# A change to a kernel

A Trainium2 kernel in raw Bass. Each change is traced through the code before it is run; then its result is given, and at the end why.

## The inputs

From the reference program:

~~~python
D_MODEL = 1024
BATCH = 1
SEQ = 1024
DEPTH = 1
RWKV_HEAD = 64
D_RWKV = D_MODEL // 2
N_RWKV_HEADS = D_RWKV // RWKV_HEAD
DECAY_LORA = 64
AAA_LORA = 64
GATE_LORA = 160
LN_X_EPS = 64e-5
D_CONV = D_MODEL // 2
CONV_WIDTH = 3
N_MEM = 256
N_XHEADS = 4
XHEAD_DIM = D_MODEL // N_XHEADS
D_FF = 4 * D_MODEL
RMS_EPS = 1e-6
SPLITS = (D_RWKV, D_RWKV, D_RWKV, DECAY_LORA, AAA_LORA, GATE_LORA,
          D_CONV, D_CONV, D_CONV,
          D_MODEL, D_MODEL)
D_IN = sum(SPLITS)
RWKV_COLS = 3 * D_RWKV + DECAY_LORA + AAA_LORA + GATE_LORA
CHUNK = 64
SB_BLOCK = 128
EPS = 1e-6
DN_HEADS = 4
DN_DK = 128
DN_DV = 128
DN_CONV = 4
SB_HEADS = 8
SB_DH = 64
DN_WIDTH = DN_HEADS * DN_DV
SB_WIDTH = SB_HEADS * SB_DH
N_BRANCH = 2
A_QKV1 = 2 * DN_HEADS * DN_DK + DN_WIDTH
A_Z1 = A_QKV1 + DN_WIDTH
A_B1 = A_Z1 + DN_HEADS
A_A1 = A_B1 + DN_HEADS
B_QKV1 = A_A1 + 3 * SB_WIDTH
B_Z1 = B_QKV1 + SB_WIDTH
G1 = B_Z1 + N_BRANCH * D_MODEL
PROJ_WIDTH = G1
_drawn_inputs = setup_inputs
def setup_inputs(seed=0):
    out = dict(first_inputs(seed))
    for name, value in second_inputs(seed + 1).items():
        if name != "x":
            out[name + "_2"] = value
    return out
def setup_inputs(seed=0):
    import zlib
    import numpy as np
    out = dict(_drawn_inputs(seed))
    spreads = {}
    factors = {'b_gate': 8.0,
     'w_lora_w': 8.0,
     'a0': 5.452,
     'k_k': 3.851,
     'k_a': 3.616,
     'ln_x_w': 3.795,
     'ln_x_b': 8.0,
     'norm_xattn': 8.0,
     'norm_mem': 6.83,
     'norm_gain_2': 4.627,
     'b_gate_2': 8.0,
     'dn_out_gain_2': 8.0,
     'sb_q_gain_2': 8.0,
     'sb_k_gain_2': 8.0}
    for name, (base, spread) in spreads.items():
        noise = np.random.default_rng([zlib.crc32(name.encode()), seed]).standard_normal(out[name].shape)
        drawn = base * np.exp(spread * noise) if base else spread * noise
        out[name] = __import__('jax').numpy.asarray(drawn.astype(out[name].dtype))
    for name, factor in factors.items():
        out[name] = (out[name] * factor).astype(out[name].dtype)
    return out
~~~

## The kernel

This version passes the check below. Parts that the changes do not touch are left out, as marked.

~~~python
from contextlib import ExitStack
import concourse.bass as bass
from concourse import mybir
F32 = mybir.dt.float32
F32R = mybir.dt.float32r
ALU = mybir.AluOpType
ACT = mybir.ActivationFunctionType
AX_X = mybir.AxisListType.X
P = 128
SEQ = 1024
HALF = 512
D = 1024
# ... lines 13 to 30 left out
def wait(eng, sem, value):
    if not (isinstance(value, int) and value <= 0):
        eng.wait_ge(sem, value)
# ... lines 34 to 42 left out
    def wait(self, eng, value=None):
        wait(eng, self.sem, self.total + self.shift if value is None else value)
def rolled(eng, n, body, *steps):
    starts = [s.total for s in steps]
    body(0)
    if n > 1:
# ... lines 49 to 53 left out
        assert [s.total - a for s, a in zip(steps, starts)] == per, "turns count alike"
# ... lines 55 to 61 left out
    def __init__(self, core, sources, turns, shift=0):
        self.core, self.sources, self.turns, self.shift = core, sources, turns, shift
# ... lines 64 to 135 left out
    def multiply_early(self, pe, parts, hi, lo, before, banks=None):
# ... lines 137 to 174 left out
    def subtract(self, eng, beside=None):
# ... lines 176 to 293 left out
    c.w_raw = sb("w_raw", [P, 3, KT, P])
# ... lines 295 to 312 left out
    c.ps = ctx.enter_context(nc.psum_tensor("ps", [P, 8, HALF], F32))
# ... lines 314 to 414 left out
        for k in range(4):
            self.fetch(sp, k)
    def split_row(self, pool, k):
        c = self.c
        pool.wait_ge(self.loaded[k % 2], 16 * (k // 2 + 1))
        pool.tensor_tensor(self.hi[k], self.raw[k % 2], c.ones[:, 0:1].broadcast_to([P, D]), ALU.mult).then_inc(self.rounded, 1)
        pool.wait_ge(self.rounded, k + 1)
        pool.tensor_tensor(self.lo[k], self.raw[k % 2], self.hi[k].bitcast(F32), ALU.subtract).then_inc(self.split, 1)
    def split_some(self, pool, n):
        c, end = self.c, self.merged.t0 + self.merged.total
        for k in range(n):
            pool.wait_ge(c.tile_done, end - n + k + 1)
            self.split_row(pool, k)
        self.split_row(pool, n)
    def products(self, pe, half, k, t):
        c = self.c
        cut = slice(half * HALF, (half + 1) * HALF)
        for a, w in ((c.h_hi, self.hi), (c.h_lo, self.hi), (c.h_hi, self.lo)):
            last = pe.matmul(c.ps[:, t], a[:, k, t * P:(t + 1) * P], w[k][:, cut], start=k == 0 and a is c.h_hi and w is self.hi,
                             stop=k == KT - 1 and w is self.lo, skip_group_check=True)
        return last
    def multiply_early(self, pe, parts, hi, lo, before, banks):
        for k in range(2):
            before(k)
            pe.wait_ge(self.split, k + 1)
            for t in range(TILES):
                if k == 0 and t == TILES // 2:
                    banks(True)
                self.products(pe, 0, k, t)
    def run(self, out):
        c = self.c
        with c.nc.Block() as block:
            @block.sync
            def _(sp):
                def part(src, half, t):
                    return src[t * P:(t + 1) * P, half * HALF:(half + 1) * HALF]
                def load_x(half, t):
                    wait(sp, self.stored[t], 16 * half)
                    sp.dma_start(self.out[t][:], part(c.scratch["x_turned"], half, t)).then_inc(self.x_in[t], 16)
                def store(half, t):
                    sp.wait_ge(self.taken, half * TILES + t + 1)
                    sp.dma_start(part(out[0], half, t), self.out[t][:]).then_inc(self.stored[t], 16)
                for k in range(4, KT):
                    self.fetch(sp, k)
                    for t in (2 * k - 8, 2 * k - 7):
                        load_x(0, t)
                for t in range(TILES):
                    store(0, t)
                for t in range(TILES):
                    load_x(1, t)
                for t in range(TILES):
                    store(1, t)
                for t in range(TILES):
                    sp.wait_ge(self.stored[t], 32)
            @block.gpsimd
            def _(pool):
                for k in range(3, KT):
                    self.split_row(pool, k)
            @block.tensor
            def _(pe):
                for k in range(2, KT):
                    pe.wait_ge(self.split, k + 1)
                    for t in range(TILES):
                        last = self.products(pe, 0, k, t)
                        if k == KT - 1:
                            last.then_inc(self.done, 1)
                for t in range(TILES):
                    pe.wait_ge(self.taken, t + 1)
                    for k in range(KT):
                        last = self.products(pe, 1, k, t)
                    last.then_inc(self.done, 1)
            @block.vector
            def _(dve):
                for n in range(2 * TILES):
                    t = n % TILES
                    dve.wait_ge(self.done, n + 1)
                    dve.wait_ge(self.x_in[t], 16 * (n // TILES + 1))
                    dve.tensor_tensor(self.out[t][:], self.out[t][:], c.ps[:, t], ALU.add).then_inc(self.taken, 1)
RAW, RING = 3, 5
HK = KT // 2
# ... lines 495 to 503 stand in the diff
        self.down = d["w_down"][0].rearrange("(k p) n -> p k n", p=P)
        slots = [(c.nc.alloc_sbuf_tensor_at(f"op_hi{s}", [P, HK, P], F32R, offset=c.w_base + 4096 * s),
                  c.nc.alloc_sbuf_tensor_at(f"op_lo{s}", [P, HK, P], F32R, offset=c.w_base + 4096 * s + 2048)) for s in range(RING)]
        self.slots = slots
        self.sums = [c.nc.alloc_sbuf_tensor_at(f"op_sum{s}", [P, HK, P], F32, offset=c.w_base + 4096 * s + 2048) for s in range(RING)]
        self.loaded = [c.sem(f"op_loaded{s}") for s in range(RAW)]
        self.rounded, self.pooled, self.used = (c.sem(f"op_{n}") for n in ("rounded", "pooled", "used"))
        self.units, self.total = KT + 8 * GROUPS, 2 * KT + self.GROUP_OPS * GROUPS
    def pair_op(self, g, q):
        return 2 * KT + self.GROUP_OPS * g + self.PAIR_OPS * q
    def down_op(self, g, n):
        return self.pair_op(g, 2) + n
    def pair_pool(self, g, q):
        return 2 * KT + 30 * g + 11 * q
    def down_pool(self, g, n):
        return self.pair_pool(g, 2) + n
    def hi(self, o):
        return self.slots[(o + 1) % RING][0]
    def lo(self, o):
        return self.slots[(o + 1) % RING][1]
    def sum(self, o):
        return self.sums[(o + 1) % RING][:]
    def place(self, o):
        if o < 2 * KT:
            return "plain", o // 2, o % 2, o + 1
        g, m = divmod(o - 2 * KT, self.GROUP_OPS)
        if m >= 2 * self.PAIR_OPS:
            n = m - 2 * self.PAIR_OPS
            return "down", KT + 8 * g + 4 + n // 2, n % 2, self.down_pool(g, n) + 1
        q, m = divmod(m, self.PAIR_OPS)
        return "pair", KT + 8 * g + 2 * q, m, self.pair_pool(g, q)
    def ready(self, o):
        kind, unit, m, count = self.place(o)
        return count + self.LO[m] if kind == "pair" else count
    def raw(self, unit, half):
        return self.c.w_raw[:, unit % RAW, half * HK:(half + 1) * HK]
    def raw_down(self, unit, half):
        whole = self.c.w_raw[:, unit % RAW].rearrange("p k n -> p (k n)").rearrange("p (k n) -> p k n", k=HK)
        return whole[:, :, half * P:(half + 1) * P]
    def released(self, unit):
        if unit < KT:
            return 2 * unit + 2
        g, m = divmod(unit - KT, 8)
        if m >= 4:
            return self.down_pool(g, 2 * (m - 4) + 1) + 1
        return self.pair_pool(g, m // 2) + (self.LO6 if m % 2 else self.SUM5)
    def fetch(self, sp, unit):
        c = self.c
        if unit >= RAW:
            sp.wait_ge(self.pooled, self.released(unit - RAW))
        into, sem = c.w_raw[:, unit % RAW], self.loaded[unit % RAW]
        if unit < KT:
            sp.dma_start(into, self.xo(unit)).then_inc(sem, 16)
            return
        g, m = divmod(unit - KT, 8)
        if m < 4:
            sp.dma_start(into, self.up(4 * g + m)).then_inc(sem, 16)
        else:
            part = self.down[:, HK * g:HK * (g + 1), 2 * P * (m - 4):2 * P * (m - 3)]
            sp.dma_start(into.rearrange("p k n -> p (k n)").rearrange("p (k n) -> p k n", k=HK), part).then_inc(sem, 16)
    def load_first(self, sp):
        for unit in range(RAW):
            self.fetch(sp, unit)
    def wait_loaded(self, eng, unit):
        eng.wait_ge(self.loaded[unit % RAW], 16 * (unit // RAW + 1))
    def source(self, o):
        kind, unit, m, count = self.place(o)
        if kind == "plain":
            return unit, self.raw(unit, m)
        if kind == "down":
            return unit, self.raw_down(unit, m)
        if m in self.SUMS:
            return None, self.sum(o)
        return unit + (m == 6), self.raw(unit + (m == 6), 0 if m == 0 else 1)
    def round(self, act, o):
        if o >= self.total:
            return
        kind, unit, m, count = self.place(o)
        wait(act, self.used, o - RING + 1)
        at_unit, src = self.source(o)
        if at_unit is None:
            act.wait_ge(self.pooled, count + self.SUMS[m])
        else:
            self.wait_loaded(act, at_unit)
        act.copy(self.hi(o)[:], src).then_inc(self.rounded, 1)
    def round_pool(self, pool, o):
        at_unit, src = self.source(o)
        self.wait_loaded(pool, at_unit)
        pool.tensor_tensor(self.hi(o)[:], src, self.c.ones[:].unsqueeze(1).broadcast_to([P, HK, P]), ALU.mult).then_inc(self.rounded, 1)
    def rest(self, pool, o):
        at_unit, src = self.source(o)
        pool.wait_ge(self.rounded, o + 1)
        pool.tensor_tensor(self.lo(o)[:], src, self.hi(o)[:].bitcast(F32), ALU.subtract).then_inc(self.pooled, 1)
    def sum_into(self, pool, o, a, b, op, after):
        wait(pool, self.used, o - RING + 1)
        wait(pool, self.pooled, after)
        pool.tensor_tensor(self.sum(o), a, b, op).then_inc(self.pooled, 1)
    def split_first(self, pool):
        for o in range(RING):
            self.round_pool(pool, o)
            self.rest(pool, o)
# ... lines 605 to 621 stand in the diff
        w_hi, w_lo = self.hi(o), self.lo(o)
        for k in range(HK):
            if before:
                before(k)
            for w, a in ((w_hi, hi), (w_hi, lo), (w_lo, hi)):
                last = pe.matmul(out, w[:, k], a(k), start=start and k == 0 and w is w_hi and a is hi,
                                 stop=stop and k == HK - 1 and w is w_lo, skip_group_check=True)
        return last
    def plain_tile(self, pe, k, banks, hi, lo, before=None):
        ps = self.c.ps
        for half in range(2):
            o = 2 * k + half
            pe.wait_ge(self.pooled, self.ready(o))
            w_hi, w_lo = self.hi(o), self.lo(o)
            for j in range(HK):
                at_k = HK * half + j
                if before:
                    before(at_k)
                for w, a in ((w_hi, hi), (w_hi, lo), (w_lo, hi)):
                    for h, bank in enumerate(banks):
                        last = pe.matmul(ps[:, bank], w[:, j], a[:, at_k, h * HALF:(h + 1) * HALF],
                                         start=at_k == 0 and w is w_hi and a is hi, stop=at_k == KT - 1 and w is w_lo)
            last.then_inc(self.used, 1)
    def multiply_early(self, pe, parts, hi, lo, before, banks=None):
        self.plain_tile(pe, 0, range(2), hi, lo, before)
class MlpNorm(LateNorm):
    def __init__(self, c, aux):
        self.c, self.name = c, "norm_mlp"
        self.gain = lambda k: vec(c, "norm_mlp", k)
        self.factor = c.nc.alloc_sbuf_tensor_at("norm_mlp_factor", [P, SEQ], F32, offset=c.w_base + 4096 * RING)
        self.sq = [self.factor[:]]
        self.acc = [at(c, aux, "norm_mlp_acc", [P, SEQ])[:]]
        self.columns = at(c, aux + 4096, "norm_mlp_columns", [P, 2 * TILES])
        self.squared, self.added, self.totalled = (c.sem(f"norm_mlp_{n}") for n in ("squared", "added", "totalled"))
        self.columned, self.inverted, self.spread, self.kept = (
            c.sem(f"norm_mlp_{n}") for n in ("columned", "inverted", "spread", "kept"))
        self.bank = 7
    def pe_columns(self, pe):
        c = self.c
        pe.wait_ge(self.totalled, 1)
        for t in range(TILES):
            last = pe.matmul(c.ps[:, self.bank, 2 * t:2 * t + 2], self.acc[0][:, t * P:(t + 1) * P], c.ones[:, 0:2], start=True,
                             stop=True, skip_group_check=True)
        last.then_inc(self.columned, 1)
    def dve_invert(self, dve):
        dve.wait_ge(self.columned, 1)
        dve.tensor_scalar(self.columns[:], self.c.ps[:, self.bank, 0:2 * TILES], 1.0 / D, EPS, ALU.mult, ALU.add).then_inc(self.inverted, 1)
        dve.wait_ge(self.inverted, 1)
        dve.reciprocal(self.columns[:], self.columns[:]).then_inc(self.inverted, 1)
    def pe_spread(self, pe, h):
        c = self.c
        pe.wait_ge(self.inverted, 2)
        wait(pe, self.kept, h)
        for t in range(4):
            one = self.columns[:, 2 * (4 * h + t):2 * (4 * h + t) + 1].broadcast_to([P, P])
            last = pe.matmul(c.ps[:, self.bank, t * P:(t + 1) * P], one, c.ident[:], start=True, stop=True, skip_group_check=True)
        last.then_inc(self.spread, 1)
    def act_keep(self, act, h):
        act.wait_ge(self.spread, h + 1)
        act.copy(self.factor[:, h * HALF:(h + 1) * HALF], self.c.ps[:, self.bank]).then_inc(self.kept, 1)
def xo_mlp(c, s, src, late):
    nc, ps = c.nc, c.ps
    br_hi, br_lo = src
    half = [slice(0, HALF), slice(HALF, SEQ)]
    hid_hi, hid_lo = (at(c, BRANCH + 16384 * n, f"hid_{name}", [P, HK, SEQ], F32R) for n, name in enumerate(("hi", "lo")))
    rectified = at(c, BRANCH + 16384, "hid_rectified", [P, HK, SEQ])
    t3, t4 = ([at(c, 16384 * n + 8192 * m, f"mlp_t{n + 3}{'hl'[m]}", [P, HK, HALF], F32R) for m in range(2)] for n in range(2))
    t2 = [at(c, 2 * BRANCH + 8192 * m, f"mlp_t2{'hl'[m]}", [P, HK, HALF], F32R) for m in range(2)]
    norm = MlpNorm(c, 2 * BRANCH + 16384)
    kept_fifth = at(c, 2 * BRANCH + 16384, "mlp_fifth", [P, HALF])
    assert c.aux_base + 32 + 2 * BRANCH + 16384 + 4096 + 8 * TILES <= 229376
    gain = norm.gain
    A, B, C, DD, E = range(5)
    added, diffed, zed, formed = (c.sem(f"xo_{n}") for n in ("added", "diffed", "zed", "formed"))
    h_rounded, h_split, t_rounded, t_split = (c.sem(f"mlp_{n}") for n in ("h_rounded", "h_split", "t_rounded", "t_split"))
    xcopied, xadded = c.sem("mlp_xcopied"), c.sem("mlp_xadded")
    evicted, hid_rounded, hid_ready = c.sem("hid_evicted"), c.sem("hid_rounded"), c.sem("hid_ready")
    half_done, down_free = c.sem("down_half_done"), c.sem("down_free")
    def fifth(p):
        return kept_fifth[:] if p else rectified[:, HK - 1, half[1]]
    b11 = [lambda k, buf=buf: buf[:, k, half[0]] for buf in (c.h_hi, c.h_lo)]
    t1 = [lambda k, buf=buf: buf[:, k, half[1]] for buf in (c.h_hi, c.h_lo)]
    b21 = [lambda k, buf=buf: buf[:, HK + k, half[0]] for buf in (c.h_hi, c.h_lo)]
    b22 = [lambda k, buf=buf: buf[:, HK + k, half[1]] for buf in (c.h_hi, c.h_lo)]
    t2_at, t3_at, t4_at = ([lambda k, buf=buf: buf[:, k] for buf in t] for t in (t2, t3, t4))
    def down_halves(n):
        return (1, 0) if n == 0 else (0, 1)
    def bank_of(g, n, place):
        return 5 + (16 * g + 2 * n + place) % 3
    late.begin()
    late.weights.begin()
    with nc.Block() as block:
        @block.sync
        def _(sp):
            for unit in range(RAW, s.units):
                s.fetch(sp, unit)
            for u in range(2):
                sp.wait_ge(s.pooled, s.released(s.units - RAW + u))
                late.weights.fetch(sp, u, 0)
        @block.gpsimd
        def _(pool):
            for o in range(RING, 2 * KT):
                s.rest(pool, o)
            for g in range(GROUPS):
                for q in range(2):
                    s.pool_pair(pool, g, q)
                for n in range(KT):
                    s.rest(pool, s.down_op(g, n))
            for u in range(2):
                pool.wait_ge(s.used, s.total - 2 + u)
                late.weights.split_tile(pool, 0, u)
            late.weights.ahead = 2
        @block.tensor
        def _(pe):
            for k in range(1, KT):
                wait(pe, added, k - 1)
                s.plain_tile(pe, k, (2 * (k % 2), 2 * (k % 2) + 1), br_hi, br_lo)
            def pair(g, q):
                p, o = 2 * g + q, s.pair_op(g, q)
                def after_split(sem, first):
                    return (lambda k: pe.wait_ge(sem, first + k + 1)) if p == 0 else None
                if p:
                    pe.wait_ge(hid_ready, 4 * p - 3)
                else:
                    pe.wait_ge(added, KT - 1)
                s.product(pe, o, ps[:, A], *b11, before=after_split(h_split, 0)).then_inc(s.used, 1)
# ... lines 748 to 755 stand in the diff
                s.product(pe, o + 4, ps[:, B], *t3_at, start=False, before=after_split(t_split, 2 * HK)).then_inc(s.used, 1)
                if p == 0:
                    norm.pe_spread(pe, 0)
                s.product(pe, o + 5, ps[:, C], *b22, start=False).then_inc(s.used, 1)
                if p == 0:
                    norm.pe_spread(pe, 1)
                pe.wait_ge(xcopied, 3 * p + 3)
                s.product(pe, o + 6, ps[:, DD], *t4_at, start=False, before=after_split(t_split, 3 * HK)).then_inc(s.used, 1)
            def down_first(g):
                o, done = s.down_op(g, 0), 8 * g
                pe.wait_ge(s.pooled, s.ready(o))
                for place in range(2):
                    wait(pe, down_free, 16 * g + place - 2)
                if g == 0:
                    pe.wait_ge(t_split, 4 * HK)
                    pe.wait_ge(norm.kept, 2)
                w_hi, w_lo = s.hi(o), s.lo(o)
                for k in range(HK):
                    for place, h in enumerate(down_halves(0)):
                        pe.wait_ge(hid_ready, done + (4, 4, 7 - h, 6 + 2 * (1 - h))[k] if k != 2 else done + (5, 7)[h])
                        for w, a in ((w_hi, hid_hi), (w_hi, hid_lo), (w_lo, hid_hi)):
                            last = pe.matmul(ps[:, bank_of(g, 0, place)], w[:, k], a[:, k, half[h]],
                                             start=k == 0 and w is w_hi and a is hid_hi, stop=k == HK - 1 and w is w_lo)
                        if k == HK - 1:
                            last.then_inc(s.used if place else half_done, 1)
            def down(g, n):
                o = s.down_op(g, n)
                for place, h in enumerate(down_halves(n)):
                    wait(pe, down_free, 16 * g + 2 * n + place - 2)
                    last = s.product(pe, o, ps[:, bank_of(g, n, place)], lambda k: hid_hi[:, k, half[h]], lambda k: hid_lo[:, k, half[h]])
                    last.then_inc(s.used if place else half_done, 1)
            for g in range(GROUPS):
                for q in range(2):
                    pair(g, q)
                down_first(g)
                for n in range(1, KT):
                    down(g, n)
            late.weights.multiply_early(pe, [([ps[:, 0], ps[:, 1]], range(KT))], *late.dst, lambda k: pe.wait_ge(late.split, k + 1))
        @block.scalar
        def _(act):
            def form_bank(k):
                return 6 + k % 2
            def scaled(k, bank):
                act.activation(ps[:, bank], c.x[:, k, half[1]], ACT.Copy, scale=gain(k)).then_inc(zed, 1)
            def round_t2(k):
                act.wait_ge(formed, k + 1)
                act.copy(t2[0][:, k], ps[:, form_bank(k)]).then_inc(t_rounded, 1)
            s.round(act, RING)
            for k in range(KT):
                if k:
                    s.round(act, 2 * k + 4)
                    s.round(act, 2 * k + 5)
                act.wait_ge(added, k + 1)
                if k < HK:
                    act.activation(c.h_hi[:, k, half[0]], c.x[:, k, half[0]], ACT.Copy, scale=gain(k)).then_inc(h_rounded, 1)
                    act.wait_ge(diffed, k + 1)
                    act.activation(c.h_hi[:, k, half[1]], ps[:, 4 + k % 2], ACT.Copy, scale=gain(k)).then_inc(t_rounded, 1)
                else:
                    wait(act, t_split, k - 1 if k >= HK + 2 else 0)
                    scaled(k, form_bank(k))
                    act.activation(c.h_hi[:, k], c.x[:, k], ACT.Copy, scale=gain(k)).then_inc(h_rounded, 1)
                    if k > HK:
                        round_t2(k - HK - 1)
                norm.square(act, k)
            round_t2(HK - 1)
            def seed_u(p):
                act.wait_ge(s.used, s.pair_op(p // 2, p % 2) + 1)
                wait(act, xadded, 2 * p)
                act.copy(ps[:, B], ps[:, A]).then_inc(xcopied, 1)
            def keep_fifth(p):
                act.wait_ge(s.used, s.pair_op(p // 2, p % 2) + 2)
                wait(act, xadded, 2 * p)
                act.copy(fifth(p), ps[:, E]).then_inc(xcopied, 1)
            def seed_last(p):
                act.wait_ge(s.used, s.pair_op(p // 2, p % 2) + 5)
                wait(act, hid_ready, 4 * p)
                act.copy(ps[:, DD], ps[:, B]).then_inc(xcopied, 1)
            def round_hidden(p, n, k, h, bank):
                act.wait_ge(evicted, 4 * p + n + 1)
                act.copy(hid_hi[:, 2 * (p % 2) + k, half[h]], ps[:, bank]).then_inc(hid_rounded, 1)
            def begin_third(k):
                wait(act, t_split, 2 * HK + k - 1 if k > 1 else k * (HK + 3))
                scaled(HK + k, 5 + k % 2)
            def begin_fourth(k):
                act.wait_ge(t_split, 2 * HK + k + 3 if k < 2 else 3 * HK + k - 1)
# ... lines 841 to 872 left out
            round_hidden(0, 0, 0, 0, A)
# ... lines 874 to 877 left out
            round_hidden(0, 3, 1, 0, DD)
            for g in range(GROUPS):
                for q in range(2):
                    p, o = 2 * g + q, s.pair_op(g, q)
                    if p == 0:
                        continue
                    seed_u(p)
                    s.round(act, o + 4)
                    keep_fifth(p)
                    s.round(act, o + 5)
                    s.round(act, o + 6)
                    round_hidden(p, 0, 0, 0, A)
                    s.round(act, o + 7)
                    seed_last(p)
                    s.round(act, o + 8)
                    round_hidden(p, 1, 1, 1, E)
                    s.round(act, o + 9)
                    round_hidden(p, 2, 0, 1, C)
                    s.round(act, o + 10)
                    round_hidden(p, 3, 1, 0, DD)
                for n in range(KT):
                    s.round(act, s.down_op(g, n) + 4)
                    if g == GROUPS - 1:
                        act.wait_ge(down_free, 16 * g + 2 * n + 2)
                        late.act(act, n)
        @block.vector
        def _(dve):
            v = c.v_steps
            def split_b(k):
                dve.wait_ge(h_rounded, k + 1)
                cut = half[0] if k < HK else slice(0, SEQ)
                dve.scalar_tensor_tensor(out=c.h_lo[:, k, cut], in0=c.x[:, k, cut], scalar=gain(k), in1=c.h_hi[:, k, cut].bitcast(F32),
                                         op0=ALU.mult, op1=ALU.subtract).then_inc(h_split, 1)
            def split_t1(k):
                dve.wait_ge(t_rounded, k + 1)
                dve.scalar_tensor_tensor(out=c.h_lo[:, k, half[1]], in0=ps[:, 4 + k % 2], scalar=gain(k),
                                         in1=c.h_hi[:, k, half[1]].bitcast(F32), op0=ALU.mult, op1=ALU.subtract).then_inc(t_split, 1)
            def less(k, h, bank):
                v.mark(dve.scalar_tensor_tensor(out=ps[:, bank], in0=c.x[:, k, half[h]], scalar=gain(k), in1=ps[:, bank],
                                                op0=ALU.mult, op1=ALU.subtract))
                v.wait(dve)
            def form_t2(k):
                dve.wait_ge(zed, k + 1)
                less(k, 1, 6 + k % 2)
                less(k, 0, 6 + k % 2)
                dve.sem_inc(formed, 1)
            def form_t3(k):
                dve.wait_ge(zed, HK + k + 1)
                less(k, 1, 5 + k % 2)
                dve.sem_inc(formed, 1)
            def form_t4(k):
                dve.wait_ge(zed, 2 * HK + k + 1)
                less(k, 1, 5 + k % 2)
                less(k, 0, 5 + k % 2)
                less(HK + k, 0, 5 + k % 2)
                dve.sem_inc(formed, 1)
            def split_t(t, n, k, bank):
                dve.wait_ge(t_rounded, HK * n + k + 1)
                dve.tensor_tensor(t[1][:, k], ps[:, bank], t[0][:, k].bitcast(F32), ALU.subtract).then_inc(t_split, 1)
            for k in range(KT):
                dve.wait_ge(s.used, 2 * k + 2)
                dve.tensor_tensor(c.x[:, k], c.x[:, k], ps[:, 2 * (k % 2):2 * (k % 2) + 2, :].rearrange("p b n -> p (b n)"),
                                  ALU.add).then_inc(added, 1)
                if k < HK:
                    dve.wait_ge(added, k + 1)
                    dve.tensor_tensor(ps[:, 4 + k % 2], c.x[:, k, half[1]], c.x[:, k, half[0]], ALU.subtract).then_inc(diffed, 1)
                if k:
                    split_b(k - 1)
                    if k <= HK:
                        split_t1(k - 1)
                    else:
                        form_t2(k - 1 - HK)
                        if k > HK + 1:
                            split_t(t2, 1, k - 2 - HK, 6 + k % 2)
                if k > 1:
                    norm.dve_add(dve, k - 1)
            form_t2(HK - 1)
            split_b(KT - 1)
            split_t(t2, 1, HK - 2, 6)
            split_t(t2, 1, HK - 1, 7)
# ... lines 958 to 964 stand in the diff
                o = s.pair_op(p // 2, p % 2)
                dve.wait_ge(s.used, o + 5)
                dve.wait_ge(xcopied, 3 * p + 3)
                dve.tensor_tensor(ps[:, E], ps[:, B], fifth(p), ALU.add).then_inc(xadded, 1)
            def evict(p, product, k, h, bank):
                dve.wait_ge(s.used, s.pair_op(p // 2, p % 2) + product + 1)
                r = rectified[:, 2 * (p % 2) + k, half[h]]
                v.mark(dve.scalar_tensor_tensor(out=r, in0=ps[:, bank], scalar=0.0, in1=norm.factor[:, half[h]], op0=ALU.max,
                                                op1=ALU.mult))
                v.wait(dve)
                dve.scalar_tensor_tensor(out=ps[:, bank], in0=ps[:, bank], scalar=0.0, in1=r, op0=ALU.max,
                                         op1=ALU.mult).then_inc(evicted, 1)
            def split_hidden(p, n, k, h, bank):
                at_k = 2 * (p % 2) + k
                dve.wait_ge(hid_rounded, 4 * p + n + 1)
                dve.tensor_tensor(hid_lo[:, at_k, half[h]], ps[:, bank], hid_hi[:, at_k, half[h]].bitcast(F32),
                                  ALU.subtract).then_inc(hid_ready, 1)
            form_t3(0)
            form_t3(1)
            split_t(t3, 2, 0, 5)
            form_t3(2)
            split_t(t3, 2, 1, 6)
            add_fifth(0)
            form_t3(3)
            split_t(t3, 2, 2, 5)
            norm.dve_invert(dve)
            split_t(t3, 2, 3, 6)
            form_t4(0)
            form_t4(1)
            split_t(t4, 3, 0, 5)
            form_t4(2)
            split_t(t4, 3, 1, 6)
            form_t4(3)
            split_t(t4, 3, 2, 5)
            split_t(t4, 3, 3, 6)
            dve.tensor_tensor(c.both_gains[:], c.vec[:, c.col["norm_final"]:c.col["norm_final"] + KT],
                              c.vec[:, c.col["norm_gain_2"]:c.col["norm_gain_2"] + KT], ALU.mult).then_inc(late.gains, 1)
            for g in range(GROUPS):
                for q in range(2):
# ... lines 1004 to 1012 stand in the diff
                    evict(p, 4, 1, 1, E)
                    evict(p, 5, 0, 1, C)
                    split_hidden(p, 1, 1, 1, E)
                    evict(p, 6, 1, 0, DD)
                    split_hidden(p, 2, 0, 1, C)
                    split_hidden(p, 3, 1, 0, DD)
                for n in range(KT):
                    for place, h in enumerate(down_halves(n)):
                        if place:
                            dve.wait_ge(s.used, s.down_op(g, n) + 1)
                        else:
                            dve.wait_ge(half_done, 8 * g + n + 1)
                        dve.tensor_tensor(c.x[:, n, half[h]], c.x[:, n, half[h]], ps[:, bank_of(g, n, place)], ALU.add).then_inc(down_free, 1)
                    if g == GROUPS - 1:
                        if n:
                            late.dve_rest(dve, n - 1)
                        if n > 1:
                            late.dve_add(dve, n - 1)
            late.dve_rest(dve, KT - 1)
            late.dve_total(dve)
N_HEADS = 8
HEAD = 64
D_RWKV = N_HEADS * HEAD
CT = D_RWKV // P
RWKV_COLS = 3 * D_RWKV + 288
DECAY = -0.6065306597126334
STORED = ["a_t", "r_t", "k_t", "b_t", "v_t", "bonus_t", "gate_t"]
class LoraTail:
    def __init__(self, c, weights):
        self.c, self.weights = c, weights
    def act_copy(self, act, plain, mu):
        c = self.c
        self.weights.done(act, 0, 2)
        act.copy(plain[:, 0:1], c.eps[:, 3:4]).then_inc(self.copied, 1)
        act.activation(plain[:, 1:SEQ + 1], c.ps[:, 4:6].rearrange("p b n -> p (b n)"), ACT.Copy, scale=mu).then_inc(self.copied, 1)
    def act_sigmoid(self, act, plain):
        act.wait_ge(self.mixed, 1)
        act.activation(self.c.gate_in2[0:32, :], plain[0:32, 0:SEQ], ACT.Sigmoid).then_inc(self.made, 1)
    def dve(self, dve, plain, rest):
        c = self.c
        dve.wait_ge(self.copied, 2)
        dve.scalar_tensor_tensor(out=plain[:, 0:SEQ], in0=c.ps[:, 4:6].rearrange("p b n -> p (b n)"), scalar=rest,
                                 in1=plain[:, 0:SEQ], op0=ALU.mult, op1=ALU.add).then_inc(self.mixed, 1)
def rwkv_features(c):
    nc, d = c.nc, c.dram
    tile = tile_of(d["w_in"][0])
    out = [scratch(c, f"rwkv_{name}", [CT, P, SEQ]) for name in STORED]
    order = [4, 0, 8]
    weights = Weights(c, [lambda i, o=o: tile(i, 1, o) for o in order], CT)
    mid = BLOCK // 2 - 1
    base = 18432
    def buf(name, width=SEQ):
        nonlocal base
        b = at(c, base, f"rw_{name}", [P, width])
        base += 4 * ((width + 7) // 8 * 8)
        return b
    plain = [buf(f"plain_{n}", SEQ + 1) for n in "krv"]
    k, r, v_b = (p[:, 0:SEQ] for p in plain)
    log_w, a_gate, gate, kk, kf, b_b, rk, l_b, e_neg = (
        buf(n) for n in ("log_w", "a_gate", "gate", "kk", "kf", "b", "rk", "l", "e_neg"))
    l_prev, bonus, sq = log_w, rk, e_neg
    lora_s = buf("lora_s", 3 * P)
    resets = buf("resets", HALF)
    factor = buf("factor", 2 * TILES)
    rest = buf("rest", 16)
    assert c.aux_base + 32 + base <= 229376, base
    sides = c.ones_64[:].rearrange("p (two n) -> p two n", two=2)[:, :, 0]
    others = len(c.stage_sems)
    copied, mixed, cleared = c.sem("rw_copied"), c.sem("rw_mixed"), c.sem("rw_cleared")
    c.reset_made = c.sem("rw_reset_made")
    staged, lora_out, lora_taken = c.sem("rw_staged"), c.sem("rw_lora_out"), c.sem("rw_lora_taken")
    keyed, squared, totalled, rooted = (c.sem(f"rw_{n}") for n in ("keyed", "squared", "totalled", "rooted"))
    inverted, spread, normed = c.sem("rw_inverted"), c.sem("rw_spread"), c.sem("rw_normed")
    decayed, negated, exps = c.sem("rw_decayed"), c.sem("rw_negated"), c.sem("rw_exps")
    weighed, summed, made, bonus_made = (c.sem(f"rw_{n}") for n in ("weighed", "summed", "made", "bonus_made"))
    stored = {n: c.sem(f"rw_stored_{n}") for n in STORED}
    c.done_with += [sem for sem in c.stage_sems[others:] if sem not in stored.values()]
    c.features_stored = [(stored[n], 16 * CT) for n in STORED]
    src = dict(zip(STORED, (kk[:], r, kf[:], b_b[:], v_b, bonus[:], gate[:])))
    dst = dict(zip(STORED, out))
    def both(bank):
        return c.ps[:, bank:bank + 2].rearrange("p b n -> p (b n)")
    def build(scan_in, tail):
        weights.begin()
        with nc.Block() as block:
            @block.sync
            def _(sp):
                def store(i, n, sem, count):
                    sp.wait_ge(sem, count)
# ... lines 1102 to 1235 left out
            def _(dve):
                v = c.v_steps
                mu = c.col["mu_shift"]
                v.mark(dve.tensor_scalar(rest[:, 0:15], c.vec[:, mu:mu + 15], -1.0, 1.0, ALU.mult, ALU.add))
                v.wait(dve)
                tail.dve(dve, plain[2], rest[:, 14:15])
                dve.wait_ge(cleared, 2)
                def mix(i, n):
# ... lines 1244 to 1246 left out
                    dve.scalar_tensor_tensor(out=p, in0=both(2 * n), scalar=rest[:, col:col + 1], in1=p, op0=ALU.mult,
# ... lines 1248 to 1372 left out
    for bank, buf, which in ((banks[1], t, 0), (banks[2], t_t, 1)):
# ... lines 1374 to 1385 left out
def numbered(order):
    count = {}
    for turn in range(-1, TILES + 1):
        for name, lag in order:
            if 0 <= turn + lag < TILES:
                count[name, turn + lag] = len(count) + 1
    return count
# ... lines 1393 to 1415 left out
    def wait(self, eng, i):
        eng.wait_ge(self.loaded[i % 2], 64 * (i // 2 + (1 if i % 2 else 2)))
def rwkv_scan(c, following, first_in):
    nc = c.nc
    ps = c.ps
# ... lines 1421 to 1462 left out
    def product(eng, name, i):
        if i >= 0:
            eng.wait_ge(products, pe_count[name, i])
# ... lines 1466 to 1980 left out
        self.copied, self.product, self.ended, self.made, self.rounded, self.split = (
            c.sem(f"conv_{n}") for n in ("copied", "product", "ended", "made", "rounded", "split"))
# ... lines 1983 to 2047 left out
def gates(c, name, w_in, first_column, bias):
# ... lines 2049 to 2053 left out
    def build(side, sig, after=None, late=None, following=lambda sp, weights: None):
# ... lines 2055 to 2064 left out
        with nc.Block() as block:
# ... lines 2066 to 2162 left out
            def _(dve):
                def evict(i, u):
                    weights.done(dve, i, u)
                    wait(dve, gated, i * per + u)
                    apart(c, dve)
                    dve.tensor_tensor(fresh[:], c.ps[:, 2 * (u % 2):2 * (u % 2) + 2].rearrange("p b n -> p (b n)"), factor[:],
                                      ALU.mult).then_inc(freed, 1)
                def turn(i):
                    for h in range(2):
                        if late:
                            evict(i, 2 * h)
                        side.dve(dve, i, h)
                        if late:
                            evict(i, 2 * h + 1)
# ... lines 2177 to 2748 left out
    ps = c.ps
# ... lines 2750 to 3336 left out
DELTA_PE = [("x1", 0), ("n3", -2), ("tr0", 0), ("tr5", -1), ("s3", -2), ("t1", 0), ("r0", -1), ("x2", 0), ("tr1", 0), ("n0", -1),
            ("t2", 0), ("s0", -1), ("x3", 0), ("tr2", 0), ("kn0", 0), ("r1", -1), ("t3", 0), ("n1", -1), ("x4", 0), ("tr3", 0),
            ("kn1", 0), ("s1", -1), ("t4", 0), ("r2", -1), ("qk", 0), ("x5", 0), ("tr4", 0), ("n2", -1), ("kk", 1), ("t5", 0),
            ("s2", -1), ("r3", -1)]
# ... lines 3341 to 3349 left out
def delta_rule(c, following):
    nc = c.nc
    ps = c.ps
# ... lines 3353 to 3387 left out
    rest, v_new = (buf_w(n, [P, 2, P]) for n in ("rest", "v_new"))
# ... lines 3389 to 3405 left out
    def numbered(order):
        count = {}
        for turn in range(-1, TURNS + 2):
            for name, lag in order:
                if 0 <= turn + lag < TURNS:
                    count[name, turn + lag] = len(count) + 1
        return count
    pe_count, dve_count, act_count, pool_count = (numbered(o) for o in (DELTA_PE, DELTA_DVE, DELTA_ACT, DELTA_POOL))
    def product(eng, name, j):
        if j >= 0:
            eng.wait_ge(products, pe_count[name, j])
# ... lines 3417 to 3439 left out
    with nc.Block() as block:
# ... lines 3441 to 3557 left out
        def _(pe):
# ... lines 3559 to 3627 left out
            def solved(j, n):
                r, b = divmod(n, 2)
                copy(pe, f"r{n}", j)
                for a in range(2):
                    for hp in range(2):
                        last = pe.matmul(ps[rows[hp], 3, (2 + a) * P:(3 + a) * P], t_t[j % 2][rows[hp], b, 2 * r + a], rest[rows[hp], a],
# ... lines 3634 to 3755 left out
        def _(act):
# ... lines 3757 to 3763 left out
            def take_rest(j, n):
                product(act, f"r{n}", j)
                for a in range(2):
                    chunk = 4 * j + n
                    last = act.activation(rest[:, a], ps[:, 3, a * P:(a + 1) * P], ACT.Copy, scale=c.half_beta[:, chunk, a:a + 1])
# ... lines 3769 to 3934 left out
def stick_breaking(c, following, inputs):
# ... lines 3936 to 3968 left out
    ps = c.ps
    with nc.Block() as block:
        @block.sync
        def _(sp):
# ... lines 3973 to 3980 left out
            for sem, count in c.gates_stored:
                sp.wait_ge(sem, count)
# ... lines 3983 to 4171 left out
    gate(side, sig, after=ShortConv(c, side, merge_weights))
# ... lines 4173 to 4203 left out
~~~

## The check

Each version is built for the chip and then run in the instruction-level simulator with its race detector on. The run must end, and the outputs must be finite and agree with the reference within bounds. A version can fail by a data race, a semaphore race, a deadlock, NaN or inf, wrong values, a read of memory that it has not written, or a refusal by the build. The simulator fills memory that was never written with NaN and refuses most reads of bytes that still belong to an earlier tile.

## Change 1, to the kernel above

~~~diff
--- before.py
+++ after.py
@@ -495,9 +495,9 @@
 GROUPS = 8
 class MlpStream:
     PAIR_OPS, GROUP_OPS = 7, 22
-    SUM1, LO0, SUM3, LO1, LO2, SUM4, SUM5, LO3, LO4, LO5, LO6 = range(1, 12)
+    SUM1, LO0, SUM2, LO1, SUM4, SUM5, LO2, LO3, LO4, LO5, LO6 = range(1, 12)
     LO = (LO0, LO1, LO2, LO3, LO4, LO5, LO6)
-    SUMS = {1: SUM1, 3: SUM3, 4: SUM4, 5: SUM5}
+    SUMS = {1: SUM1, 2: SUM2, 4: SUM4, 5: SUM5}
     def __init__(self, c):
         self.c, d = c, c.dram
         self.xo, self.up = tile_of(d["w_xo"][0]), tile_of(d["w_up"][0])
@@ -605,17 +605,16 @@
     def pool_pair(self, pool, g, q):
         o, unit, count = self.pair_op(g, q), KT + 8 * g + 2 * q, self.pair_pool(g, q)
         a11, a12, a21, a22 = self.raw(unit, 0), self.raw(unit, 1), self.raw(unit + 1, 0), self.raw(unit + 1, 1)
-        s1, s2 = self.sum(o + 1), self.sum(o + 3)
+        s1, s2 = self.sum(o + 1), self.sum(o + 2)
         self.wait_loaded(pool, unit + 1)
         self.sum_into(pool, o + 1, a21, a22, ALU.add, 0)
         self.wait_loaded(pool, unit)
         self.rest(pool, o)
-        self.sum_into(pool, o + 3, s1, a11, ALU.subtract, count + self.SUM1)
+        self.sum_into(pool, o + 2, s1, a11, ALU.subtract, count + self.SUM1)
         self.rest(pool, o + 1)
-        self.rest(pool, o + 2)
         self.sum_into(pool, o + 4, a21, a11, ALU.subtract, 0)
-        self.sum_into(pool, o + 5, a12, s2, ALU.subtract, count + self.SUM3)
-        for m in (3, 4, 5, 6):
+        self.sum_into(pool, o + 5, a12, s2, ALU.subtract, count + self.SUM2)
+        for m in (2, 3, 4, 5, 6):
             self.rest(pool, o + m)
     def product(self, pe, o, out, hi, lo, start=True, stop=True, before=None):
         pe.wait_ge(self.pooled, self.ready(o))
@@ -748,8 +747,8 @@
                 wait(pe, hid_ready, 4 * p - 2)
                 s.product(pe, o + 1, ps[:, E], *t1, before=after_split(t_split, 0)).then_inc(s.used, 1)
                 pe.wait_ge(xcopied, 3 * p + 1)
-                s.product(pe, o + 2, ps[:, A], *b21, start=False, before=after_split(h_split, HK)).then_inc(s.used, 1)
-                s.product(pe, o + 3, ps[:, B], *t2_at, start=False, before=after_split(t_split, HK)).then_inc(s.used, 1)
+                s.product(pe, o + 2, ps[:, B], *t2_at, start=False, before=after_split(t_split, HK)).then_inc(s.used, 1)
+                s.product(pe, o + 3, ps[:, A], *b21, start=False, before=after_split(h_split, HK)).then_inc(s.used, 1)
                 if p == 0:
                     norm.pe_columns(pe)
                 pe.wait_ge(xadded, 2 * p + 1)
@@ -958,7 +957,7 @@
             norm.dve_total(dve)
             def add_fifth(p):
                 o = s.pair_op(p // 2, p % 2)
-                dve.wait_ge(s.used, o + 4)
+                dve.wait_ge(s.used, o + 3)
                 dve.wait_ge(xcopied, 3 * p + 2)
                 dve.tensor_tensor(ps[:, C], ps[:, B], fifth(p), ALU.add).then_inc(xadded, 1)
             def end_fifth(p):
@@ -1004,9 +1003,9 @@
                     p = 2 * g + q
                     if p == 0:
                         dve.wait_ge(norm.kept, 2)
-                    evict(p, 2, 0, 0, A)
                     if p:
                         add_fifth(p)
+                    evict(p, 3, 0, 0, A)
                     split_hidden(p, 0, 0, 0, A)
                     end_fifth(p)
                     dve.wait_ge(xadded, 2 * p + 2)
~~~

### Trace

1. The diff, hunk by hunk.
 - Constants: the pool order becomes SUM1=1, LO0=2, SUM2=3, LO1=4, SUM4=5, SUM5=6, LO2=7, LO3=8, LO4=9, LO5=10, LO6=11. `SUMS` now has key 2 in place of 3.
 - `pool_pair`: `s2` moves to `sum(o + 2)`; `rest(o + 2)` moves behind the SUM5 operation. Touches `w_raw`, the `op_lo`/`op_sum` slots and `pooled`.
 - PE `pair`: product 2 is now `t2` into bank B, and product 3 is `b21` into bank A.
 - `add_fifth`: the wait becomes `used >= o + 3`.
 - DVE loop: `add_fifth` comes before the eviction of A, which now waits for product 3.

2. Do the constants match the pool's issue order? The sequence is sum(o+1), rest(o), sum(o+2), rest(o+1), sum(o+4), sum(o+5), then rests of 2, 3, 4, 5, 6. Counting `pooled` increments gives 1 through 11 in exactly that order, so each name carries its true count, and `pair_pool` still advances by 11.

3. Do weights follow the products? `source` gives `self.sum(o)` for m=2, which holds `s1 - a11`, the operand formerly at m=3. For m=3 it gives `self.raw(unit + (m == 6), 0 if m == 0 else 1)`, which is `raw(unit, 1)`, that is a12, the operand formerly at m=2. PE pairs t2 with m=2 and b21 with m=3. The arithmetic is kept, and SUM5 is still `a12 - s2`.

4. Are the slots safe? With `(o + 1) % RING`, sum(o+2) shares its slot with o-3, and `sum_into` waits `used >= o - 2`, so product o-3 is finished. sum(o+5) shares the slot of o and waits `used >= o + 1`. `s2` must survive until SUM5 reads it: it lies in the lo slot of o+2, and `rest(o+2)` overwrites it at count 7, after SUM5 at count 6. The hi rounding of o+2 reads it after `pooled >= count + 3`. But `rest(o+2)` writes `lo` over its own source `sum`, element by element in place, as the other sums do; it first waits for `rounded >= o + 3`, so the hi part is taken. The pool's write after its own read of `s2` in SUM5 is as before, when `s2` lay in the lo slot of o+3 and `rest(o+3)` followed SUM5 in the same way. Nothing new fails here.

5. Is there a cycle? For p=0, o=16. ACT `round(18)` waits `pooled >= count + 3`; SUM2 waits `used >= 14`, the end of plain tile 6, which needs `added >= 5`. ACT `round(19)` waits `used >= 15`, half of tile 7, which needs `added >= 6`. DVE provides these without the later rounds. SUM5 at 21 waits `used >= 17`, product 0, whose weights need only LO0 at count 2. For a middle pair, p=1, o=23: product 4 waits `xadded >= 3`, which `add_fifth(1)` gives after `used >= 26` (product 2) and `xcopied >= 5` (`keep_fifth(1)`, needing `used >= 25`). No wait points back. The p=0 rounds of o+4 and later lie in left-out lines, so those cannot be followed fully.

6. Are the banks ordered? PE waits `xcopied >= 3p + 1` before product 2, so `seed_u` has copied A into B before t2 adds onto B, and before product 3 touches A. `add_fifth` reads B with `used >= o + 3`, three products done, so t2 is in B; product 4 writes B only after `xadded >= 2p + 1`. `evict(p, 3, 0, 0, A)` waits `used >= o + 4`, product 3. The order on DVE, with `add_fifth` first, only makes product 4 available earlier. The write to C follows the previous pair's `split_hidden` of C on DVE, which waited for ACT's read. These close.

7. The raw buffers: a12 has moved from m=2 to m=3, so when is it last read? Three readers exist. SUM5 reads it at count 6. ACT's `round(o+3)` reads `raw(unit, 1)`. The pool's `rest(o+3)` reads the same bytes as `src` in `pool.tensor_tensor(self.lo(o)[:], src, ...)` and raises `pooled` to count 8. In the earlier order the low part of a12 was LO2=5, before SUM5=7, so SUM5 was the last read of the even unit. Now LO3=8 follows SUM5=6.

8. Who may overwrite those bytes? `released(unit)` is untouched: for an even m below 4 it returns `self.pair_pool(g, m // 2) + self.SUM5`, now pair_pool + 6. `fetch(unit + RAW)` waits `pooled >= released(unit)` and starts a DMA into `w_raw[:, unit % RAW]`.
 For g=0, q=0: unit = KT = 8, slot 8 % 3 = 2, pair_pool = 16, released = 22. Fetch of unit 11 also goes to slot 2 and starts at `pooled` = 22. The reads of a12 by `rest(19)` end only at `pooled` = 24. Does anything else hold SP back? Fetch 10 waits only for released(7) = 16, which is passed earlier, and `fetch` has no other wait. Does ACT's read come before? `round(19)` waits `used >= 15`, and no wait of SUM5 or SP covers its completion either; but `rest(19)` alone suffices.
 A middle case, g=3, q=1: unit 34, slot 1, pair_pool = 16 + 90 + 11 = 117; unit 37 is fetched into slot 1 at 123, while LO3 is counted at 125. The last pairs behave alike, since the down units refill the same slots.

9. Could the DMA latency hide it? The Trainium skill gives about 2 µs of fixed DMA cost, mostly completion receipt, and about 2.6 cycles per element for a two-input GpSimd operation. `rest(o+2)` and `rest(o+3)` cover 512 elements each, over 1 µs apiece, and `rest(o+3)` also waits for ACT. Timing does not order them in any case; no semaphore lies between the DMA write and the GpSimd read.

10. Odd units: a21 and a22 are released at LO6=11, still the pair's last operation. Down units use `down_pool`, unchanged. No second early release appears.

11. Weighing: relabelled counts, slots, banks and DVE waits hold. The fault is `released` returning SUM5 for the even unit although `rest(o+3)` now reads a12 two pool operations later. It occurs at the first pair on every schedule as an unordered DMA write against a pool read. Wrong values could follow if the bytes change in time, but the race detector should meet the unordered pair first. The forecast is a data race on `w_raw`.

Verdict before the run: it fails with a data race (chance of passing: 3 in 100).

### Result

The version failed with a data race.

~~~text
RaceCondition: Single-core race (core 0)
WRITE(w_raw) without proper synchronization with prior op READ(w_raw) which is Pool instruction #267, but this WRITE is only synchronized with Pool instructions through #265. The current op is SDMA packets on HWDGE queue of SP (qSPDynamicHW) engines 0,1,2,3,4,5,6,7,8,9,10,11,12,13,14,15 (#380 on engine 0).
Prior Instruction I-10736 :  PL TensorTensor wait:S[op_rounded]>=20 out=[dt.float32r@op_lo0_9526_set:[[512, 128], [1, 512]]] in=[dt.float32@w_raw_set+2560:[[3072, 128], [1, 512]], dt.float32@op_hi0_9525_set:[[512, 128], [1, 512]]] op=AluOpType.subtract  update:S[op_pooled]++1
Current Instruction I-10568 :  SP DMACopy wait:S[op_pooled]>=22 out=[dt.float32@w_raw_set+2048:[[3072, 128], [128, 8], [1, 128]]] in=[dt.float32@in_w_up_dram_set+384:[[4096, 128], [524288, 8], [1, 128]]] queue=qSPDynamicHW mode=Copy oob_is_err=True cce_op=AluOpType.bypass single_packet=False ant_dge_precooked=True  update:S[op_loaded2]+=16
~~~

## Trying a fix

Steps 7, 8 and 11 found this fault. The read waiting for `op_rounded` >= 20 is `rest(19)`, on `w_raw_set+2560`, the second half of slot 2; the write waits for `op_pooled` >= 22. `released` must return LO3 for even pair units, making that wait 24.

~~~diff
--- before.py
+++ after.py
@@ -547,5 +547,5 @@
         if m >= 4:
             return self.down_pool(g, 2 * (m - 4) + 1) + 1
-        return self.pair_pool(g, m // 2) + (self.LO6 if m % 2 else self.SUM5)
+        return self.pair_pool(g, m // 2) + (self.LO6 if m % 2 else self.LO3)
     def fetch(self, sp, unit):
         c = self.c
~~~

At LO3 the pool has finished SUM4, SUM5 and `rest(o + 3)`, and that rest follows ACT's rounding of the same half, so every read precedes the refill. The new risk is a later fetch closing a cycle. LO3 needs only units fetched before the waiting one and products up to o, so none appears. The left-out ACT lines of the first pair remain the main doubt, as the race stopped the run there. Chance of passing: 89 in 100.

The patched version failed with a data race.

~~~text
RaceCondition: Single-core race (core 0)
WRITE(ps) without proper synchronization with prior op READ(ps) which is DVE instruction #778, but this WRITE is only synchronized with DVE instructions through #777.
Prior Instruction I-16278 : DVE TensorTensor wait:S[hid_rounded]>=3 out=[dt.float32r@hid_lo_10536_set+512:[[4096, 128], [1, 512]]] in=[dt.float32@ps_set+1024:[[4096, 128], [1, 512]], dt.float32@hid_hi_10535_set+512:[[4096, 128], [1, 512]]] op=AluOpType.subtract  update:S[hid_ready]++1
Current Instruction I-16283 : DVE TensorTensor wait:S[mlp_xcopied]>=5 out=[dt.float32@ps_set+1024:[[4096, 128], [1, 512]]] in=[dt.float32@ps_set+512:[[4096, 128], [1, 512]], dt.float32@mlp_fifth_10547_set:[[512, 128], [1, 512]]] op=AluOpType.add  update:S[mlp_xadded]++1
~~~

### A second try, on top of the first

The first fault is gone: the run passes the refill of `w_raw` and meets another one. DVE #778, waiting for `hid_rounded` >= 3, is `split_hidden(0, 2, 0, 1, C)`, reading bank C. The current write, waiting for `mlp_xcopied` >= 5, is `add_fifth(1)`; it is synchronized only through #777. Step 6 relied on DVE program order here. Before the change, `evict(p, 2, 0, 0, A)` stood between the two, and its marked instruction and `v.wait(dve)` ordered the read. Moving `add_fifth` ahead of it removed that; products 0 to 2 wait only for `hid_ready` 4p - 2. The missing count is 4p - 1. For p even and above 0 the down products already supply it; E, A and DD have waits through PE or ACT. A wait in `add_fifth` keeps the new order.

~~~diff
--- before.py
+++ after.py
@@ -959,4 +959,5 @@
                 o = s.pair_op(p // 2, p % 2)
                 dve.wait_ge(s.used, o + 3)
+                wait(dve, hid_ready, 4 * p - 1)
                 dve.wait_ge(xcopied, 3 * p + 2)
                 dve.tensor_tensor(ps[:, C], ps[:, B], fifth(p), ALU.add).then_inc(xadded, 1)
~~~

The third `split_hidden` of pair p - 1 raises `hid_ready` to 4p - 1, so the wait covers the read of C. DVE issues that increment earlier in its own order, so no cycle arises, and for p = 0 `wait` skips the negative count. The later increment to 4p is ordered after the counted ones. A further ordering lost with the moved eviction could remain, but the other bank writes trace back to waits that cover them. Chance of passing: 88 in 100.

The patched version passed the check.

The run confirms the two edits together, in the simulator only, as the patched version was not run on a chip. They cure both faults and keep the whole change. The even unit's refill gives up its overlap with the rests at counts 7 and 8. The `hid_ready` line was not run alone. What the second try says of the marked instruction rests partly on the left-out code of `v.mark`.

## Why change 1 failed

A refill must wait for the last read by a compute engine of the bytes it replaces, and a release count is right only while no such reader can still be reading when that count is reached. The code and the first message decide that; SUM5 after LO2 protected it before.

The second fault lies within DVE: the check does not take issue order alone there as ordering a write after an earlier read. The second message bears it out for the check; the run does not show that a chip would get bank C wrong.

A chip can be harmed by the refill, since no semaphore holds the DMA until `rest(o + 3)` has read the bytes: the Trainium skill gives HWDGE about 0.6 µs to first byte, while two 512-element Pool operations take roughly 2.2 µs at 2.6 cycles per element.

The trace in hindsight. The forecast was right, by the real cause, and steps 7 and 8 decided it.

Step 6 is false where it says "These close" for bank C. For odd p, `add_fifth` now follows the split of C with no wait on it. The reason given, "follows the previous pair's `split_hidden` of C on DVE", is issue order only. Step 6 is also false in saying that the new order "only makes product 4 available earlier": it also takes `add_fifth` ahead of the waits of the eviction. Step 11 repeats the error in "DVE waits hold". The second run named this pair, for p = 1, once the first fault was gone.

Step 5 left the first pair's later rounds open on left-out lines. The patched version ran to its end with them, so the simulator met no deadlock there.

To carry over. When a change reorders operations that read a shared load buffer, find the new last reader of each unit and recompute the semaphore count at which the next DMA may refill it, even when the release function is not in the diff. When an operation moves ahead of another on its own engine, check which waits the other one had supplied.
